# A change to a kernel

A Trainium2 kernel in Tile. Each change is traced through the code before it is run; then its result is given, and at the end why.

## The inputs

From the reference program:

~~~python
D_MODEL = 1024
BATCH = 1
SEQ = 256
DEPTH = 2
N_BRANCHES = 4
BRANCH_WIDTH = D_MODEL // N_BRANCHES
MOBA_HEADS = 4
MOBA_HEAD_DIM = BRANCH_WIDTH // MOBA_HEADS
MOBA_BLOCK = 256
MOBA_TOPK = 3
Q_BLOCK = 128
CONV_WIDTH = 3
POOL_WINDOWS = (2, 4, 8, 16)
POOL_GROUP = BRANCH_WIDTH // len(POOL_WINDOWS)
DIFF_HEADS = 4
DIFF_V_DIM = BRANCH_WIDTH // DIFF_HEADS
DIFF_QK_DIM = DIFF_V_DIM // 2
REL_BUCKETS = 32
REL_MAX_DIST = 128
N_ATTN_HEADS = MOBA_HEADS + DIFF_HEADS
N_MIX_SLICES = 10
W_IN_WIDTH = N_MIX_SLICES * BRANCH_WIDTH + N_BRANCHES * D_MODEL
D_FF_DENSE = 2816
N_EXPERTS = 8
TOP_K_EXPERTS = 2
D_FF_EXPERT = 3584
N_DENSE = (DEPTH + 1) // 2
N_MOE = DEPTH // 2
RMS_EPS = 1e-6
SUBLN_EPS = 1e-5
NEG_INF = -1e30
kernel_name = "hybrid_moba_conv_pool_diffattn_moe"
_drawn_inputs = setup_inputs
def setup_inputs(seed: int = 0) -> dict:
    key = jax.random.key(seed)
    ks = jax.random.split(key, 20)
    def nrm(k, shape, scale):
        return jax.random.normal(k, shape, jnp.float32) * scale
    return {
        "x": nrm(ks[0], (BATCH, SEQ, D_MODEL), 1.0),
        "bias_table": nrm(ks[1], (REL_BUCKETS, N_ATTN_HEADS), 0.5),
        "mix_norm_g": 1.0 + nrm(ks[2], (DEPTH, D_MODEL), 0.05),
        "w_in": nrm(ks[3], (DEPTH, D_MODEL, W_IN_WIDTH), D_MODEL ** -0.5),
        "conv_w": nrm(ks[4], (DEPTH, CONV_WIDTH, BRANCH_WIDTH), CONV_WIDTH ** -0.5),
        "pool_w": nrm(ks[5], (DEPTH, len(POOL_WINDOWS), POOL_GROUP, POOL_GROUP), POOL_GROUP ** -0.5),
        "pool_scale": 1.0 + nrm(ks[6], (DEPTH, BRANCH_WIDTH), 0.1),
        "diff_lambda": nrm(ks[7], (DEPTH, 4, DIFF_QK_DIM), 0.1),
        "diff_subln_g": 1.0 + nrm(ks[8], (DEPTH, DIFF_V_DIM), 0.05),
        "branch_proj": nrm(ks[9], (DEPTH, N_BRANCHES, BRANCH_WIDTH, D_MODEL), BRANCH_WIDTH ** -0.5),
        "w_out": nrm(ks[10], (DEPTH, D_MODEL, D_MODEL), D_MODEL ** -0.5),
        "ffn_norm_g": 1.0 + nrm(ks[11], (DEPTH, D_MODEL), 0.05),
        "dense_w1": nrm(ks[12], (N_DENSE, D_MODEL, D_FF_DENSE), D_MODEL ** -0.5),
        "dense_w3": nrm(ks[13], (N_DENSE, D_MODEL, D_FF_DENSE), D_MODEL ** -0.5),
        "dense_w2": nrm(ks[14], (N_DENSE, D_FF_DENSE, D_MODEL), D_FF_DENSE ** -0.5),
        "moe_router": nrm(ks[15], (N_MOE, D_MODEL, N_EXPERTS), D_MODEL ** -0.5),
        "moe_w1": nrm(ks[16], (N_MOE, N_EXPERTS, D_MODEL, D_FF_EXPERT), D_MODEL ** -0.5),
        "moe_w3": nrm(ks[17], (N_MOE, N_EXPERTS, D_MODEL, D_FF_EXPERT), D_MODEL ** -0.5),
        "moe_w2": nrm(ks[18], (N_MOE, N_EXPERTS, D_FF_EXPERT, D_MODEL), D_FF_EXPERT ** -0.5),
        "final_norm_g": 1.0 + nrm(ks[19], (D_MODEL,), 0.05),
    }
def setup_inputs(seed=0):
    import zlib
    import numpy as np
    out = dict(_drawn_inputs(seed))
    spreads = {}
    factors = {}
    for name, (base, spread) in spreads.items():
        noise = np.random.default_rng([zlib.crc32(name.encode()), seed]).standard_normal(out[name].shape)
        drawn = base * np.exp(spread * noise) if base else spread * noise
        out[name] = __import__('jax').numpy.asarray(drawn.astype(out[name].dtype))
    for name, factor in factors.items():
        out[name] = (out[name] * factor).astype(out[name].dtype)
    return out
~~~

## The kernel

This version passes the check below. Parts that the changes do not touch are left out, as marked.

~~~python
import math
from contextlib import ExitStack
import numpy as np
import concourse.bass as bass
import concourse.tile as tile
from concourse import mybir
F32 = mybir.dt.float32
F32R = mybir.dt.float32r
BF16 = mybir.dt.bfloat16
I32 = mybir.dt.int32
U32 = mybir.dt.uint32
AF = mybir.ActivationFunctionType
# ... lines 13 to 16 left out
P = 128
D = 1024
S = 256
KC = D // P
NT = S // P
DEPTH = 2
BW = 256
FF = 2816
NE = 8
# ... lines 26 to 34 left out
WARM = 36
RAW_BUFS = 3
SPLIT_BUFS = 3
RAW2_BUFS = 8
FINE = 20
# ... lines 40 to 57 left out
def _buckets():
# ... lines 59 to 63 left out
    oh = np.zeros((NBUCKET + 1, EXT), np.float32)
    for m in range(EXT):
        dist = 255 - m
# ... lines 67 to 74 stand in the diff
        self.nsplit = 0
        self.ntake = 0
    def load(self, n=1):
        for _ in range(n):
            if self.nraw == len(self.specs):
                return
            ap = self.specs[self.nraw]
            pool, tag = self.raws[self.nraw % len(self.raws)]
# ... lines 83 to 89 stand in the diff
            self.nraw += 1
    def start(self, parts):
        t, a = self.made[self.nsplit]
        hi = self.sp.tile([P, 2048], F32R, name="whi", tag="whi")
        lo = self.sp.tile([P, 2048], F32R, name="wlo", tag="wlo")
        n = 2048 // parts
        self.open = t, a, hi, lo, [slice(q * n, (q + 1) * n) for q in range(parts)]
    def high(self, q):
        t, a, hi, lo, cols = self.open
        self.nc.scalar.copy(out=hi[:, cols[q]], in_=t[:, cols[q]])
    def low(self, q):
        t, a, hi, lo, cols = self.open
        self.nc.vector.tensor_sub(lo[:, cols[q]], t[:, cols[q]], hi[:, cols[q]])
    def done(self):
        t, a, hi, lo, cols = self.open
        self.open = None
        self.made[self.nsplit] = (hi.rearrange("p (a b) -> p a b", a=a), lo.rearrange("p (a b) -> p a b", a=a))
        self.nsplit += 1
        self.load(self.nsplit + len(self.raws) - self.nraw)
# ... lines 109 to 115 stand in the diff
        if self.open is None:
            return
        for q in range(len(self.open[4])):
            self.low(q)
        self.done()
    def split(self, parts=1):
        self.begin(parts)
        self.finish()
    def ahead(self, n, parts=1):
        while self.nsplit < min(self.ntake + n, len(self.specs)):
            self.split(parts)
    def take(self, look=2, parts=1):
        self.ahead(1 + look, parts)
        r = self.made[self.ntake]
        self.made[self.ntake] = None
        self.ntake += 1
        return r
def trunk(tc, x, bias_table, mix_norm_g, w_in, conv_w, pool_w, pool_scale, diff_lambda, diff_subln_g,
          branch_proj, w_out, ffn_norm_g, dense_w1, dense_w3, dense_w2, moe_router, moe_w1, moe_w3,
          moe_w2, final_norm_g, identity, consts, mconsts, onehot, out):
    nc = tc.nc
    ctx = ExitStack()
    with ctx:
        ctx.enter_context(tc.manual_schedule())
        cp = ctx.enter_context(tc.tile_pool(name="cp", bufs=1))
# ... lines 141 to 144 left out
        rawp = ctx.enter_context(tc.tile_pool(name="rawp", bufs=RAW_BUFS))
        spl = ctx.enter_context(tc.tile_pool(name="spl", bufs=SPLIT_BUFS))
        np_ = ctx.enter_context(tc.tile_pool(name="np", bufs=2))
        hp = ctx.enter_context(tc.tile_pool(name="hp", bufs=1))
        sm = ctx.enter_context(tc.tile_pool(name="sm", bufs=4))
        def wk(name="wk"):
            return ps.tile([P, 512], F32, name=name, tag="wk")
# ... lines 152 to 154 left out
        def mm3(o, lhs, rhs, first, last):
            mm(o, lhsT=lhs[0], rhs=rhs[0], start=first, stop=False)
            mm(o, lhsT=lhs[0], rhs=rhs[1], start=False, stop=False)
            mm(o, lhsT=lhs[1], rhs=rhs[0], start=False, stop=last)
# ... lines 159 to 169 stand in the diff
        for l in range(DEPTH):
            specs += [win_spec(l, mix_cols[n]) for n in mix_names]
            for b in branch_order:
                gates = [win_spec(l, 10 * BW + b * D + j * 256) for j in range(4)]
                proj = [branch_proj[l, b].rearrange("(k p) n -> p k n", p=P)]
                specs += proj + gates if b == branch_order[-1] else gates + proj
            wo = w_out[l].rearrange("(k p) n -> p k n", p=P)
            specs += [wo[:, 4 * k:4 * k + 4, n * 512:(n + 1) * 512] for n in range(2) for k in range(2)]
            if l % 2 == 0:
                j = l // 2
                up = [[w[j].rearrange("(k p) n -> p k n", p=P)[:, :, u * 256:(u + 1) * 256] for u in range(FF // 256)]
                      for w in (dense_w1, dense_w3)]
                dn = [dense_w2[j, u * 256:(u + 1) * 256, :].rearrange("(k p) n -> p k n", p=P) for u in range(FF // 256)]
                for u in range(FF // 256 + 1):
                    if u < FF // 256:
# ... lines 185 to 191 stand in the diff
        onesb = cp.tile([P, P], BF16, name="onesb")
# ... lines 193 to 200 stand in the diff
        nc.sync.dma_start(out=vrow[32:40, :], in_=final_norm_g.rearrange("(k p) -> k p", p=P))
        st.load(RAW_BUFS)
# ... lines 203 to 207 left out
        rt = cp.tile([P, KC, NE], F32, name="rt")
# ... lines 209 to 225 left out
        upperb = cp.tile([P, P], BF16, name="upperb")
# ... lines 227 to 231 left out
        sg = cp.tile([P, DEPTH], F32, name="sg")
        neglam = cp.tile([P, DEPTH], F32, name="neglam")
        bias = pre.tile([P, 8, S], F32, name="bias")
        def new_ss():
            return sm.tile([P, 2], F32, name="ss", tag="ss")
        def split_pair(pool, shape, tag, bufs=None):
            return (pool.tile(shape, F32R, name=tag + "h", tag=tag + "h", bufs=bufs),
                    pool.tile(shape, F32R, name=tag + "l", tag=tag + "l", bufs=bufs))
        def keep_warm(n):
            pt = wk("kw")
            for _ in range(n):
                mm(pt[:, 0:P], lhsT=onesb, rhs=onesb, start=True, stop=True)
        def spread(row, pt):
            for k in range(4):
                mm(pt[:, k * P:(k + 1) * P], lhsT=ident[0:40, row + k:row + k + 1].to_broadcast([40, P]), rhs=vrow,
                   start=True, stop=True)
        def sumsq(t, n, ss, guard=True):
            junk = np_.tile([P, 512], BF16, name="junk", tag="junk", bufs=1)
            nc.scalar.activation(out=junk, in_=xs[:, t, n * 512:(n + 1) * 512], func=AF.Square,
                                 accum_out=ss[:, n:n + 1])
            if n == 0 and guard:
                add_eps(ss)
        def add_eps(ss):
            nc.vector.tensor_scalar_add(ss[:, 0:1], ss[:, 0:1], D * RMS_EPS)
        def rstd(ss, r=None):
            v = sm.tile([P, 1], F32, name="v", tag="v")
            nc.vector.tensor_scalar(out=v, in0=ss[:, 1:2], scalar1=ss[:, 0:1], scalar2=1.0 / D, op0=ALU.add,
                                    op1=ALU.mult)
            if r is None:
                r = sm.tile([P, 1], F32, name="r", tag="r")
# ... lines 262 to 271 stand in the diff
                c = slice((4 * b + k) * P, (4 * b + k + 1) * P)
                mm(pt[:, k * P:(k + 1) * P], lhsT=xs[:, t, c], rhs=dg, start=True, stop=True)
            return pt
        def residual(t, n, pt):
            o = xs[:, t, n * 512:(n + 1) * 512]
            nc.vector.tensor_add(o, o, pt)
        class Norm:
            def __init__(self, row, tag):
                self.row = row
                self.hT = split_pair(hp, [P, KC, S], tag)
                self.ss = [new_ss() for _ in range(NT)]
                self.dg = [None] * NT
                self.h = {}
            def part(self, t, n):
# ... lines 286 to 293 stand in the diff
                pt = norm_rows(t, self.dg[t], b)
                g = vecs[:, self.row + 4 * b:self.row + 4 * b + 4].unsqueeze(2).to_broadcast([P, 4, P])
                h = pre.tile([P, 4, P], F32, name="h32", tag="h32", bufs=4)
                nc.vector.tensor_mul(h, pt.rearrange("p (k t) -> p k t", k=4), g)
                copy_act(self.hT[0][self.part_of(t, b)], h)
                self.h[t, b] = h
# ... lines 300 to 335 stand in the diff
            ext = mx.tile([8, EXT], F32, name="ext", tag="lg", bufs=2)
            nc.vector.tensor_copy(out=ext, in_=pe_[0:8, 0:EXT])
            scr = dp.tile([8, EXT], F32, name="scr")
            nc.gpsimd.dma_start(out=scr, in_=ext)
            hk = mx.tile([P, 8, S], F32, name="hk", tag="mg")
# ... lines 341 to 343 left out
        def setup_bias2(hk):
            for q in range(4):
                pb = wk("pb")
                mm(pb, lhsT=cmx[:, M_J:M_J + P], rhs=hk[:, 2 * q:2 * q + 2, :], start=True, stop=True)
                nc.vector.tensor_copy(out=bias[:, 2 * q:2 * q + 2, :], in_=pb.rearrange("p (h s) -> p h s", h=2))
        def setup_lam(mx):
            pv = wk("pv")
            nc.tensor.transpose(pv[:, 0:18], vrow2, ident[0:18, 0:18])
# ... lines 352 to 356 left out
            nc.vector.tensor_mul(rt, rt, vecs[:, r0:r0 + 8].unsqueeze(2).to_broadcast([P, KC, NE]))
            pr = mx.tile([P, DEPTH, 2, 32], F32, name="pr", tag="lg", bufs=2)
            nc.vector.tensor_mul(pr, dl[:, :, 0:4:2, :], dl[:, :, 1:4:2, :])
            sl = sm.tile([P, DEPTH, 2], F32, name="sl", tag="sl", bufs=1)
            nc.vector.tensor_reduce(out=sl, in_=pr, axis=AX.X, op=ALU.add)
            el = sm.tile([P, DEPTH, 2], F32, name="el", tag="el", bufs=1)
            nc.scalar.activation(out=el, in_=sl, func=AF.Exp)
# ... lines 364 to 388 stand in the diff
            def scores(q, k, os_, kk, c, h):
                maps = len(os_)
# ... lines 391 to 393 left out
                lgs, pts, out_ = [], [], []
                cols = ((0, P, P), (P, P + S, 0))
                for o in os_:
# ... lines 397 to 399 left out
                    pts.append(pt)
                for m in range(maps):
                    lg = mx.tile([P, P + S], F32, name="lg", tag="lg", bufs=2)
                    for t, (c0, c1, b0) in enumerate(cols):
                        nc.vector.tensor_tensor_reduce(out=lg[:, c0:c1], in0=pts[m][:, c0:c1], in1=bias[:, h, b0:S],
                                                       scale=-1.0, scalar=3.0e38, op0=ALU.add, op1=ALU.min,
                                                       accum_out=nm[:, m, t:t + 1])
                    lgs.append(lg)
                for m in range(maps):
                    p = mx.tile([P, P + S], F32, name="p", tag="p", bufs=3)
                    for t, (c0, c1, b0) in enumerate(cols):
                        nc.scalar.activation(out=p[:, c0:c1], in_=lgs[m][:, c0:c1], func=AF.Exp, scale=-1.0,
                                             bias=nm[:, m, t:t + 1], accum_out=sx[:, m, t:t + 1])
                    out_.append(p)
                return out_, rs, sx
            def transposed(p):
                pt = acc("tp")
                nc.tensor.transpose(pt[:, 0:P], p[:, 0:P], ident)
# ... lines 418 to 480 left out
                    on = mx.tile([P, 512], F32, name="on", tag="s2")
# ... lines 482 to 516 left out
            def pool_mm():
# ... lines 518 to 523 left out
                y[2] = split_pair(mx, [P, 2, S], "yc")
# ... lines 525 to 530 left out
            def conv():
                cv = mx.tile([P, 2, S], F32, name="cv", tag="t2", bufs=5)
# ... lines 533 to 536 left out
                        nc.vector.scalar_tensor_tensor(out=cv[:, c, :], in0=upad[:, c, i:i + S], scalar=w[i],
                                                       in1=cv[:, c, :], op0=ALU.mult, op1=ALU.add)
                u["cv"] = cv
# ... lines 540 to 546 stand in the diff
                    if f is not None:
                        f()
                st.ahead(3)
            a_steps = []
            for i in range(6):
                s = []
                s.append((lambda h=i: a_S(h)) if i < 4 else None)
                if 0 <= i - 1 < 4:
                    s.append(lambda h=i - 1: a_T(h))
                if 0 <= i - 2 < 4:
                    s.append(lambda h=i - 2: a_V(h))
                a_steps.append(s)
            d_steps = []
            for i in range(6):
                s = []
                s.append((lambda h=i: d_S(h)) if i < 4 else None)
                if 0 <= i - 1 < 4:
                    s.append(lambda h=i - 1: d_T(h))
                if 0 <= i - 2 < 4:
                    s.append(lambda h=i - 2: d_V(h))
# ... lines 567 to 577 stand in the diff
                    pt = proj_T(w)
                    p3 = pt.rearrange("p (c s) -> p c s", c=2)
                    if name == "pc":
                        copy_act(ppad[:, :, 16:], p3)
                        after.append(pool_sums)
                    elif name == "cb":
                        nc.vector.tensor_mul(upad[:, :, 2:], p3, u["xb"])
                        after.append(conv)
                    elif name == "bb":
                        cv = u["cv"]
                        nc.vector.tensor_mul(cv, p3, cv)
                        y[1] = split_pair(mx, [P, 2, S], "yb")
                        copy_act(y[1][0], cv)
                        nc.vector.tensor_sub(y[1][1], cv, y[1][0])
                        after.append(pool_mm)
                    else:
# ... lines 594 to 610 stand in the diff
                pt = wk("bp")
                for g in range(2):
                    c = slice((2 * j + g) * P, (2 * j + g + 1) * P)
                    for k in range(2):
                        mm3(pt[:, g * S:(g + 1) * S], (w[0][:, k, c], w[1][:, k, c]),
                            (y[b][0][:, k, :], y[b][1][:, k, :]), k == 0, k == 1)
                return pt
            def gate():
                w = st.take(0)
                pt = proj_T(w)
                g = mx.tile([P, 512], F32, name="tg", tag="t2", bufs=5)
# ... lines 622 to 625 left out
            for bi, b in enumerate(branch_order[:-1]):
                tg = []
                for j in range(4):
                    tg.append(gate())
                    step()
                w = st.take(0)
# ... lines 632 to 638 left out
                step()
# ... lines 640 to 643 left out
            for j in range(4):
                pt = branch(b, w, j)
                o = mx.tile([P, 512], F32, name="pj", tag="t2", bufs=5)
                copy_act(o, pt)
                pj.append(o)
            step()
            mT = split_pair(hp, [P, KC, S], mtag)
            def merged(j):
                dst, hi, lo = mg_at(mg, j), mg_at(mT[0], j), mg_at(mT[1], j)
# ... lines 653 to 655 left out
            for j in range(4):
# ... lines 657 to 660 left out
                if j < 3:
                    step()
                merged(j)
            step()
            return mT
        def out_proj(mT, nxt, early):
            def block(pt, w2, t, ks):
                c = slice(t * P, (t + 1) * P)
                for k in ks:
                    w = w2[k // 4]
                    mm3(pt, (mT[0][:, k, c], mT[1][:, k, c]), (w[0][:, k % 4, :], w[1][:, k % 4, :]),
                        k == 0, k == KC - 1)
            hooks = []
            for n in range(2):
                w2 = [st.take(0), st.take(0)]
# ... lines 676 to 681 stand in the diff
                        block(pt, w2, t, (k,))
# ... lines 683 to 690 stand in the diff
                        st.ahead(1)
                    if n == 0 and t == 1:
# ... lines 693 to 710 stand in the diff
                f = slice(n * 512, (n + 1) * 512)
                gp = gT[i]
# ... lines 713 to 730 stand in the diff
                    for t in range(NT):
                        for n in range(2):
                            down(i - 1, w, t, n)
                    st.ahead(3)
            wl = [st.take(0), st.take(0)]
            for n in range(2):
                for q in range(2):
# ... lines 738 to 753 stand in the diff
                self.hn = hp.tile([P, NT, D], F32, name="hn", tag=tag + "h")
                self.ss = [new_ss() for _ in range(NT)]
                one = dict(bufs=1)
                self.r = sm.tile([P, NT], F32, name="rr", tag="rr", **one)
                self.lp = sm.tile([P, NT, NE], F32, name="lp", tag="lp", **one)
                self.lg = sm.tile([P, NT, NE], F32, name="lgr", tag="lgr", **one)
                self.m8 = sm.tile([P, NT, 8], F32, name="m8", tag="m8", **one)
                self.i8 = sm.tile([P, NT, 8], U32, name="i8", tag="i8", **one)
                self.fi = sm.tile([P, NT, 2], F32, name="fi", tag="fi", **one)
                self.oh = [sm.tile([P, NT, NE], F32, name=f"oh{q}", tag=f"oh{q}", **one) for q in range(2)]
                self.mkb = sm.tile([P, NT, NE], BF16, name="mkb", tag="mkb", **one)
                self.po = sm.tile([P, NT, NE], F32, name="po", tag="po", **one)
                self.sel = None
            def rows(self, t, ns=range(2)):
                for n in ns:
                    f = slice(n * 512, (n + 1) * 512)
                    nc.vector.scalar_tensor_tensor(out=self.hn[:, t, f], in0=xs[:, t, f], scalar=self.r[:, t:t + 1],
                                                   in1=self.gb[n], op0=ALU.mult, op1=ALU.mult)
            def turn(self, t, n):
                pt = wk("xt")
                for k in range(4):
                    c = slice((4 * n + k) * P, (4 * n + k + 1) * P)
                    nc.tensor.transpose(pt[:, k * P:(k + 1) * P], xs[:, t, c], ident)
                xT = self.mp.tile([P, 4, P], F32, name="xT", tag="g", bufs=2)
                for q in range(2):
                    copy_act(xT[:, 2 * q:2 * q + 2, :], pt[:, q * S:(q + 1) * S].rearrange("p (k t) -> p k t", k=2))
                self.xT = xT
            def logits(self, t, n, row=None):
                pl = wk("pl")
# ... lines 783 to 816 left out
            def part(self, t, n):
                sumsq(t, n, self.ss[t])
                if n == 0:
                    if t == NT - 1:
                        nc.vector.tensor_mul(self.hn[:, t, 0:512], xs[:, t, 0:512], self.gb[0])
                    return [(2, lambda: self.turn(t, 0)), (4, lambda: self.logits(t, 0))]
                rstd(self.ss[t], self.r[:, t:t + 1])
                def settle():
                    self.choose(t)
                    self.rows(t)
                def position():
                    self.place(t, (0,))
                    self.placed(t)
                    self.select((0, 1), 0, range(t, t + 1))
                return [(2, lambda: self.turn(t, 1)), (4, lambda: self.logits(t, 1)), (5, settle), (7, position)]
            def gather(self, ga, b, t):
# ... lines 833 to 849 stand in the diff
                rstd(self.ss[t], self.r[:, t:t + 1])
                self.gather(ga, 1, 0)
                self.logits(t, 1, True)
                nc.scalar.activation(out=self.hn[:, t, f], in_=self.hn[:, t, f], func=AF.Copy, scale=self.r[:, t:t + 1])
                for q in range(2, 4):
                    mst.high(q)
                self.place(t, (0,))
                self.gather(ga, 2, 0)
                self.choose(t)
                self.place(t, (1,))
                self.gather(ga, 3, 0)
                self.placed(t)
                self.select((0, 1), 0, range(t, t + 1))
                for q in range(2, 4):
                    mst.low(q)
                mst.done()
                for b in range(4):
                    self.gather(ga, b, t)
        def moe(l, mp, xtag, mst, route):
# ... lines 869 to 873 left out
            gt = s_("gt", [P, NT, NE])
# ... lines 875 to 917 left out
            def up(xg, q):
                pt = wk("up")
                c = slice(q * P, (q + 1) * P)
                for z in range(2):
                    w = mst.take()
                    for k in range(4):
                        kk = 4 * z + k
                        mm3(pt, (xg[z][:, 0, k, c], xg[z][:, 1, k, c]), (w[0][:, k, :], w[1][:, k, :]),
                            kk == 0, kk == KC - 1)
                return pt
# ... lines 928 to 932 left out
            def g_T(g):
# ... lines 934 to 936 left out
                gp = split_pair(mp, [P, 512], "gT", bufs=2)
# ... lines 938 to 940 left out
            def down(yp, gp, i, w, z, ns=range(2)):
                for k in range(2):
                    q = 2 * z + k
                    c = slice(q * P, (q + 1) * P)
                    for n in ns:
                        f = slice(n * 512, (n + 1) * 512)
                        mm3(yp[n], (gp[0][:, c], gp[1][:, c]), (w[0][:, k, f], w[1][:, k, f]),
                            i == 0 and q == 0, i == NB - 1 and q == 3)
# ... lines 949 to 971 left out
            for e in range(NE):
                for i in range(NB):
                    if i == 0:
                        yps[e] = [acc("y0"), acc("y1")]
                    pa = up(xg, e % 2)
                    if e == 0 and i == 2:
                        gates()
                    if prev is not None:
                        gp = g_T(prev[2])
                    pb = up(xg, e % 2)
# ... lines 982 to 1031 left out
                            t_ = mst.raws[0][0].tile([P, 2048], F32, name="raw", tag="raw")
# ... lines 1033 to 1046 left out
                        t_ = mst.raws[0][0].tile([P, 2048], F32, name="raw", tag="raw")
# ... lines 1048 to 1073 left out
            ss = [new_ss() for _ in range(NT)]
# ... lines 1075 to 1096 left out
            copy_act(y1, yp[1])
            for t in range(NT):
                sumsq(t, 0, ss[t], False)
            for t in range(NT):
                nc.vector.tensor_mul(xt[:, t, 0:512], xs[:, t, 0:512], gb[0])
            for t in range(NT):
                add_eps(ss[t])
            sc = []
            for t in range(NT):
                pt = wk("sc")
                mm(pt, lhsT=sT[e][:, t, :].bitcast(F32), rhs=y1, start=True, stop=True)
                sc.append(pt)
            rs = []
            for t in range(NT):
                o = xs[:, t, 512:1024]
                nc.vector.scalar_tensor_tensor(out=o, in0=sc[t], scalar=gt[:, t, e:e + 1], in1=o,
                                               op0=ALU.mult, op1=ALU.add)
                sumsq(t, 1, ss[t])
            for t in range(NT):
                rs.append(rstd(ss[t]))
            for t in range(NT):
                nc.scalar.activation(out=xt[:, t, 0:512], in_=xt[:, t, 0:512], func=AF.Copy, scale=rs[t])
                nc.vector.scalar_tensor_tensor(out=xt[:, t, 512:1024], in0=xs[:, t, 512:1024], scalar=rs[t],
                                               in1=gb[1], op0=ALU.mult, op1=ALU.mult)
                for n in range(2):
                    f = slice(n * 512, (n + 1) * 512)
                    nc.sync.dma_start(out=out[0, t * P:(t + 1) * P, f], in_=xt[:, t, f])
        hk = [None]
        tags = ("hA", "hB")
# ... lines 1126 to 1140 stand in the diff
                      tc.tile_pool(name="mp", bufs=1) as mp):
                    gb = []
                    for n in range(2):
                        pt = wk("gb")
                        spread(16 + 8 * l + 4 * n, pt)
                        gb.append(mp.tile([P, 512], F32, name="gb", tag=("gTh", "gTl")[n], bufs=2))
                        copy_act(gb[n], pt)
                    msp = []
                    NB = FE // 512
                    work = [(e, i) for e in range(NE) for i in range(NB)]
                    for n in range(len(work) + 1):
                        if n < len(work):
                            e, i = work[n]
                            for w_ in (moe_w1, moe_w3):
                                wv = w_[j, e].rearrange("(k p) n -> p k n", p=P)
                                msp += [wv[:, 4 * z:4 * z + 4, i * 512:(i + 1) * 512] for z in range(2)]
                        if n > 0:
                            e, i = work[n - 1]
                            wv = moe_w2[j, e, i * 512:(i + 1) * 512, :].rearrange("(k p) n -> p k n", p=P)
                            if n == len(work):
# ... lines 1161 to 1167 stand in the diff
                    moe(l, mp, there, mst, route)
_INS = ["x", "bias_table", "mix_norm_g", "w_in", "conv_w", "pool_w", "pool_scale", "diff_lambda", "diff_subln_g",
        "branch_proj", "w_out", "ffn_norm_g", "dense_w1", "dense_w3", "dense_w2", "moe_router", "moe_w1", "moe_w3",
        "moe_w2", "final_norm_g"]
def kernel(**inputs):
# ... lines 1173 to 1176 left out
    named = [(n, np.ascontiguousarray(inputs[n])) for n in _INS] + [("identity", np.eye(P, dtype=np.float32)), ("consts", _consts()), ("mconsts", _mixer_consts()), ("onehot", _buckets())]
    for name, a in named:
        arrays[f"in_{name}_dram"] = a
        args.append(nc.dram_tensor(f"in_{name}_dram", a.shape, mybir.dt.from_np(a.dtype), kind="ExternalInput").ap())
    args.append(nc.dram_tensor("out_0_dram", (1, S, D), F32, kind="ExternalOutput").ap())
# ... lines 1182 to 1185 left out
~~~

## The check

Each version is built for the chip and then run in the instruction-level simulator with its race detector on. The run must end, and the outputs must be finite and agree with the reference within bounds. A version can fail by a data race, a semaphore race, a deadlock, NaN or inf, wrong values, a read of memory that it has not written, or a refusal by the build. The simulator fills memory that was never written with NaN and refuses most reads of bytes that still belong to an earlier tile. Tile gives a tile its slot at its first write; tiles of one tag take their slots in the order in which the code first writes them, while other ready work may be reordered; a deadlock over slots is found when the kernel is built.

## Change 1, to the kernel above

~~~diff
--- before.py
+++ after.py
@@ -67,8 +67,8 @@
         oh[b[dist] if dist >= 0 else NBUCKET, m] = 1.0
     return oh
 class Stream:
-    def __init__(self, nc, split_pool, specs, raws, fine=0):
-        self.nc, self.sp, self.specs, self.raws, self.fine = nc, split_pool, specs, raws, len(specs) - fine
+    def __init__(self, nc, split_pool, specs, raws, fine=()):
+        self.nc, self.sp, self.specs, self.raws, self.fine = nc, split_pool, specs, raws, fine
         self.made = []
         self.open = None
         self.nraw = 0
@@ -83,7 +83,7 @@
             a = ap.shape[1]
             t = pool.tile([P, 2048], F32, name="raw", tag=tag)
             tv = t.rearrange("p (a b) -> p a b", a=a)
-            step = 1 if self.nraw >= self.fine else a
+            step = max(1, a // 4) if self.nraw in self.fine else a
             for q in range(0, a, step):
                 self.nc.sync.dma_start(out=tv[:, q:q + step, :], in_=ap[:, q:q + step, :])
             self.made.append((t, a))
@@ -109,7 +109,7 @@
     def begin(self, parts=1):
         if self.open is not None or self.nsplit == len(self.specs):
             return
-        self.start(4 if self.nsplit >= self.fine else parts)
+        self.start(4 if self.nsplit in self.fine else parts)
         for q in range(len(self.open[4])):
             self.high(q)
     def finish(self):
@@ -159,11 +159,16 @@
         def copy_act(o, i):
             nc.scalar.copy(out=o, in_=i)
         xs = cp.tile([P, NT, D], F32, name="xs")
+        ident = cp.tile([P, P], F32, name="ident")
         for t in range(NT):
-            nc.sync.dma_start(out=xs[:, t, :], in_=x[0, t * P:(t + 1) * P, :])
+            for n in range(2):
+                f = slice(n * 512, (n + 1) * 512)
+                nc.sync.dma_start(out=xs[:, t, f], in_=x[0, t * P:(t + 1) * P, f])
+            if t == 0:
+                nc.sync.dma_start(out=ident, in_=identity)
         def win_spec(l, c0):
             return w_in[l].rearrange("(k p) n -> p k n", p=P)[:, :, c0:c0 + 256]
-        mix_names = ["qa", "ka", "va", "qd", "kd", "vd", "pc", "xb", "cb", "bb"]
+        mix_names = ["va", "vd", "qa", "ka", "qd", "kd", "pc", "xb", "cb", "bb"]
         mix_cols = {n: i * BW for i, n in enumerate(["qa", "ka", "va", "xb", "bb", "cb", "pc", "qd", "kd", "vd"])}
         branch_order = (2, 1, 0, 3)
         specs = []
@@ -185,7 +190,7 @@
                         specs += [up[0][u], up[1][u]]
                     if u > 0:
                         specs.append(dn[u - 1])
-        st = Stream(nc, spl, specs, [(rawp, "raw")] * RAW_BUFS)
+        st = Stream(nc, spl, specs, [(rawp, "raw")] * RAW_BUFS, range(2))
         cst = cp.tile([P, NCONST], F32, name="cst")
         mhalf = cp.tile([P, 8], F32, name="mhalf")
         nc.vector.memset(mhalf, -0.5)
@@ -193,8 +198,6 @@
         nc.vector.memset(onesb, 1.0)
         warm = cp.tile([P, 8], F32, name="warm")
         nc.scalar.activation(out=warm, in_=mhalf, func=AF.Square)
-        ident = cp.tile([P, P], F32, name="ident")
-        nc.sync.dma_start(out=ident, in_=identity)
         vrow = cp.tile([40, P], F32, name="vrow")
         nc.sync.dma_start(out=vrow[0:16, :], in_=mix_norm_g.rearrange("l (k p) -> (l k) p", p=P))
         nc.sync.dma_start(out=vrow[16:32, :], in_=ffn_norm_g.rearrange("l (k p) -> (l k) p", p=P))
@@ -262,10 +265,11 @@
             nc.gpsimd.tensor_tensor(out=r, in0=v, in1=mhalf[:, 0:1], op=ALU.pow)
             return r
         def norm_head(ss):
-            r = rstd(ss)
+            return diag(rstd(ss))
+        def diag(r):
             dg = pre.tile([P, P], F32, name="dg", tag="dg", bufs=2)
             nc.vector.tensor_scalar_mul(dg, ident, r)
-            return r, dg
+            return dg
         def norm_rows(t, dg, b):
             pt = wk("pt")
             for k in range(4):
@@ -286,8 +290,8 @@
                 sumsq(t, n, self.ss[t])
                 if n == 0:
                     return []
-                self.dg[t] = norm_head(self.ss[t])[1]
-                return [(5, lambda: self.high(t, 0)), (6, lambda: self.high(t, 1))]
+                self.dg[t] = norm_head(self.ss[t])
+                return [(4, lambda: self.high(t, 0)), (5, lambda: self.high(t, 1)), (6, lambda: self.low(t, 0))]
             def part_of(self, t, b):
                 return slice(None), slice(4 * b, 4 * b + 4), slice(t * P, (t + 1) * P)
             def high(self, t, b):
@@ -300,36 +304,56 @@
             def low(self, t, b):
                 o = self.part_of(t, b)
                 nc.vector.tensor_sub(self.hT[1][o], self.h.pop((t, b)), self.hT[0][o])
-            def close(self, t, n, pt):
+            def close(self, t, n, pt, st):
                 residual(t, n, pt)
-                for b in range(2):
-                    self.low(0, b)
-                self.part(t, n)
-            def last(self, st):
-                t = NT - 1
-                keep_warm(WARM)
-                for b in range(2):
-                    self.high(t, b)
-                for b in range(2):
-                    self.low(t, b)
-                st.ahead(3)
+                self.low(0, 1)
+                for q in range(1, 4):
+                    st.high(q)
+                sumsq(t, n, self.ss[t])
+                st.low(0)
+                r = rstd(self.ss[t])
+                st.low(1)
+                self.dg[t] = diag(r)
+                for q in range(2, 4):
+                    st.low(q)
+                st.done()
+            def first(self, st):
+                w, pts = [], []
+                for i in range(2):
+                    w.append(st.take(0))
+                    pts.append(wk("fi"))
+                    rows_N(pts[i], w[i], self.hT, 0)
+                    if i == 0:
+                        for b in range(2):
+                            self.high(1, b)
+                        for b in range(2):
+                            self.low(1, b)
+                st.ahead(1)
+                for i in range(2):
+                    rows_N(pts[i], w[i], self.hT, 1)
+                return pts
         nxt = Norm(0, "hA")
         for t in range(NT):
             for n in range(2):
                 nxt.part(t, n)
-        keep_warm(64)
+        keep_warm(50)
         pv = wk("pv")
         nc.tensor.transpose(pv[:, 0:32], vrow[0:32, :], ident[0:32, 0:32])
         nc.vector.tensor_copy(out=vecs[:, 0:32], in_=pv[:, 0:32])
-        for b in range(2):
-            for t in range(NT):
-                nxt.high(t, b)
-            if b == 0:
-                st.begin(2)
-            for t in range(NT):
-                nxt.low(t, b)
-        st.finish()
-        st.ahead(3)
+        st.start(4)
+        st.high(0)
+        nxt.high(0, 0)
+        st.low(0)
+        nxt.low(0, 0)
+        st.high(1)
+        nxt.high(0, 1)
+        st.low(1)
+        nxt.low(0, 1)
+        for q in range(2, 4):
+            st.high(q)
+            st.low(q)
+        st.done()
+        st.split()
         def setup_bias(mx, oh):
             pe_ = wk("pe")
             mm(pe_[0:8, 0:EXT], lhsT=tab, rhs=oh, start=True, stop=True)
@@ -364,25 +388,25 @@
             for l in range(DEPTH):
                 nc.vector.scalar_tensor_tensor(out=neglam[:, l:l + 1], in0=el[:, l, 1:2], scalar=-LAM_INIT[l],
                                                in1=el[:, l, 0:1], op0=ALU.add, op1=ALU.subtract)
-        def mixer(l, mx, hT, mtag):
+        def rows_T(pt, w, hT):
+            for g in range(2):
+                for k in range(KC):
+                    c = slice(g * P, (g + 1) * P)
+                    mm3(pt[:, g * S:(g + 1) * S], (w[0][:, k, c], w[1][:, k, c]),
+                        (hT[0][:, k, :], hT[1][:, k, :]), k == 0, k == KC - 1)
+        def rows_N(pt, w, hT, t):
+            for k in range(KC):
+                c = slice(t * P, (t + 1) * P)
+                mm3(pt[:, t * BW:(t + 1) * BW], (hT[0][:, k, c], hT[1][:, k, c]),
+                    (w[0][:, k, :], w[1][:, k, :]), k == 0, k == KC - 1)
+        def mixer(l, mx, nxt, mtag):
+            hT = nxt.hT
             if l == 0:
                 oh = mx.tile([NBUCKET + 1, EXT], F32, name="oh", tag="lg", bufs=2)
                 small_loads(oh)
             def proj_T(w):
                 pt = wk("pj")
-                for g in range(2):
-                    for k in range(KC):
-                        c = slice(g * P, (g + 1) * P)
-                        mm3(pt[:, g * S:(g + 1) * S], (w[0][:, k, c], w[1][:, k, c]),
-                            (hT[0][:, k, :], hT[1][:, k, :]), k == 0, k == KC - 1)
-                return pt
-            def proj_N(w):
-                pt = wk("pn")
-                for t in range(NT):
-                    for k in range(KC):
-                        c = slice(t * P, (t + 1) * P)
-                        mm3(pt[:, t * BW:(t + 1) * BW], (hT[0][:, k, c], hT[1][:, k, c]),
-                            (w[0][:, k, :], w[1][:, k, :]), k == 0, k == KC - 1)
+                rows_T(pt, w, hT)
                 return pt
             u = {}
             y = [None] * 4
@@ -540,7 +564,8 @@
             side = []
             def step():
                 now = side.pop(0) if side else []
-                st.begin()
+                if st.nsplit < st.ntake + SPLIT_BUFS:
+                    st.begin()
                 rest = [f() for f in now[:1] if f is not None]
                 st.finish()
                 for f in rest + now[1:]:
@@ -567,11 +592,12 @@
                 d_steps.append(s)
             d_steps.append([d_N])
             d_steps.append([None, d_NT])
+            begun = nxt.first(st)
             for name in mix_names:
-                w = st.take(0)
+                w = None if begun else st.take(0)
                 after = []
                 if name in ("va", "vd"):
-                    pt = proj_N(w)
+                    pt = begun.pop(0)
                     u[name] = mx.tile([P, NT, BW], F32, name=name, tag=name)
                     copy_act(u[name].rearrange("p t c -> p (t c)"), pt)
                 else:
@@ -594,17 +620,17 @@
                         u[name] = mx.tile([P, 2, S], F32, name=name, tag=name)
                         sc = {"qa": 64 ** -0.5, "qd": 32 ** -0.5}.get(name, 1.0)
                         nc.scalar.activation(out=u[name], in_=p3, func=AF.Copy, scale=sc)
-                if l == 0 and name == "va":
+                if l == 0 and name == "vd":
                     hk[0] = setup_bias(mx, oh)
                     after.append(lambda: setup_lam(mx))
-                if l == 0 and name == "vd":
+                if l == 0 and name == "kd":
                     setup_bias2(hk[0])
                 step()
                 for f in after:
                     f()
-                if name == ("vd" if l == 0 else "kd"):
+                if name == ("kd" if l == 0 else "ka"):
                     side += a_steps
-                if name == "vd":
+                if name == "kd":
                     side += d_steps
             mg = mx.tile([P, KC, S], F32, name="mg", tag="mg")
             def branch(b, w, j):
@@ -676,6 +702,9 @@
                 for t in range(NT):
                     pt = acc("wo")
                     for k in range(KC):
+                        if n == 1 and t == 1 and k == 4:
+                            early.start(4)
+                            early.high(0)
                         for kk, f in hooks:
                             if kk == k:
                                 f()
@@ -683,8 +712,8 @@
                     if n == 0 and t == 1:
                         st.ahead(2)
                     if n == 1 and t == 1:
-                        nxt.close(t, n, pt)
-                        break
+                        nxt.close(t, n, pt, early)
+                        return
                     residual(t, n, pt)
                     hooks = nxt.part(t, n)
                     if n == 0 and t == 0:
@@ -693,18 +722,14 @@
                         early.begin()
                     if n == 1 and t == 0:
                         early.finish()
-            nxt.last(early)
-        def dense_ffn(fp, hT, nxt):
+        def dense_ffn(fp, now, nxt):
+            hT = now.hT
             NU = FF // 256
             ya = [[acc("ya") for n in range(2)] for t in range(NT)]
             gT = [None] * NU
             def up(w):
                 pt = wk("ab")
-                for g in range(2):
-                    c = slice(g * P, (g + 1) * P)
-                    for k in range(KC):
-                        mm3(pt[:, g * S:(g + 1) * S], (w[0][:, k, c], w[1][:, k, c]),
-                            (hT[0][:, k, :], hT[1][:, k, :]), k == 0, k == KC - 1)
+                rows_T(pt, w, hT)
                 return pt
             def down(i, w, t, n):
                 c = slice(t * P, (t + 1) * P)
@@ -713,18 +738,33 @@
                 for k in range(2):
                     mm3(ya[t][n], (gp[0][:, k, c], gp[1][:, k, c]), (w[0][:, k, f], w[1][:, k, f]),
                         i == 0 and k == 0, i == NU - 1 and k == 1)
+            def g_split(g):
+                gp = split_pair(fp, [P, 2, S], "g", bufs=2)
+                gf = [z.rearrange("p c s -> p (c s)") for z in gp]
+                copy_act(gf[0], g)
+                nc.vector.tensor_sub(gf[1], g, gf[0])
+                return gp
+            def g_turn(g):
+                pt = wk("gt")
+                for t in range(NT):
+                    for c in range(2):
+                        nc.tensor.transpose(pt[:, c * S + t * P:c * S + (t + 1) * P],
+                                            g[:, t * S + c * P:t * S + (c + 1) * P], ident)
+                return g_split(pt)
             for i in range(NU):
-                pa = up(st.take(0))
+                begun = now.first(st) if i == 0 else None
+                pa = begun[0] if begun else up(st.take(0))
                 sl = fp.tile([P, 512], F32, name="sl", tag="sl", bufs=2)
                 nc.scalar.activation(out=sl, in_=pa, func=AF.Silu)
+                if i == 1:
+                    gT[0] = g_turn(rows)
                 st.ahead(3)
-                pb = up(st.take(0))
+                pb = begun[1] if begun else up(st.take(0))
                 nc.vector.tensor_mul(sl, sl, pb)
-                gp = split_pair(fp, [P, 2, S], "g", bufs=2)
-                gf = [z.rearrange("p c s -> p (c s)") for z in gp]
-                copy_act(gf[0], sl)
-                nc.vector.tensor_sub(gf[1], sl, gf[0])
-                gT[i] = gp
+                if begun:
+                    rows = sl
+                else:
+                    gT[i] = g_split(sl)
                 st.ahead(3)
                 if 0 < i < NU - 1:
                     w = st.take(0)
@@ -738,16 +778,18 @@
                     down(NU - 2 + q, wl[q], 0, n)
                 residual(0, n, ya[0][n])
                 nxt.part(0, n)
-            for q in range(2):
-                down(NU - 2 + q, wl[q], 1, 0)
+            for n in range(2):
+                down(NU - 2, wl[0], 1, n)
+            st.start(4)
+            st.high(0)
+            nxt.high(0, 0)
+            down(NU - 1, wl[1], 1, 0)
             residual(1, 0, ya[1][0])
             nxt.part(1, 0)
-            down(NU - 2, wl[0], 1, 1)
-            nxt.high(0, 0)
             nxt.high(0, 1)
+            nxt.low(0, 0)
             down(NU - 1, wl[1], 1, 1)
-            nxt.close(1, 1, ya[1][1])
-            nxt.last(st)
+            nxt.close(1, 1, ya[1][1], st)
         class Route:
             def __init__(self, l, mp, gb, tag):
                 self.mp, self.gb = mp, gb
@@ -833,17 +875,13 @@
                 for k in (2 * b, 2 * b + 1):
                     mm(ga[b][:, (k % 2) * S:(k % 2 + 1) * S], lhsT=self.hn[:, t, k * P:(k + 1) * P],
                        rhs=self.sel[:, t, :, :], start=t == 0 and k % 2 == 0, stop=t == NT - 1 and k % 2 == 1)
-            def close(self, t, n, pt):
-                self.pt = pt
-            def last(self, mst):
-                t = NT - 1
+            def close(self, t, n, pt, mst):
                 f = slice(0, 512)
                 self.ga = ga = [acc("ga") for _ in range(4)]
-                mst.start(4)
-                residual(t, 1, self.pt)
-                for q in range(2):
-                    mst.high(q)
-                    mst.low(q)
+                residual(t, 1, pt)
+                mst.low(0)
+                mst.high(1)
+                mst.low(1)
                 self.gather(ga, 0, 0)
                 sumsq(t, 1, self.ss[t])
                 self.turn(t, 1)
@@ -1126,15 +1164,14 @@
         for l in range(DEPTH):
             here, there = tags[l % 2], tags[1 - l % 2]
             with tc.tile_pool(name=f"mx{l}", bufs=1) as mx:
-                mT = mixer(l, mx, nxt.hT, there)
+                mT = mixer(l, mx, nxt, there)
             j = l // 2
             if l % 2 == 0:
                 with tc.tile_pool(name=f"fp{l}", bufs=1) as fp:
-                    nxt = Norm(16 + 8 * l, here)
-                    out_proj(mT, nxt, st)
-                    hT = nxt.hT
+                    now = Norm(16 + 8 * l, here)
+                    out_proj(mT, now, st)
                     nxt = Norm(8 * (l + 1), there)
-                    dense_ffn(fp, hT, nxt)
+                    dense_ffn(fp, now, nxt)
             else:
                 prec.close()
                 with (tc.tile_pool(name="raw2", bufs=RAW2_BUFS, reuse_waits="tile") as raw2,
@@ -1161,7 +1198,8 @@
                                 msp += [wv[:, :, z * 512:(z + 1) * 512] for z in range(2)]
                             else:
                                 msp += [wv[:, 2 * z:2 * z + 2, :] for z in range(2)]
-                    mst = Stream(nc, spl, msp, [(raw2, "raw")] * RAW2_BUFS + [(hp, here + "l")] + [(rawp, "raw")] * RAW_BUFS, FINE)
+                    mst = Stream(nc, spl, msp, [(raw2, "raw")] * RAW2_BUFS + [(hp, here + "l")] + [(rawp, "raw")] * RAW_BUFS,
+                                 range(len(msp) - FINE, len(msp)))
                     mst.load(len(mst.raws))
                     route = Route(l, mp, gb, here)
                     out_proj(mT, route, mst)
~~~

### Trace

1. Hunks in order.
- `Stream.__init__`, `load`, `begin`: `fine` becomes a container; fine loads step `max(1, a // 4)`.
- `xs` loaded in 512-column halves; `ident` load moved up.
- `mix_names` now starts "va", "vd".
- `st` gets `range(2)`.
- `norm_head` returns `dg` only; new `diag` (tag dg, bufs 2).
- `Norm.part` hooks 4, 5, 6; `close` interleaves stream work; `last` replaced by `first` (tags wk, whi/wlo, h32).
- Prologue: manual `st.start(4)`, tile 0 only, `st.split()`.
- `rows_T`, `rows_N` hoisted; `mixer` takes `nxt`.
- `step` guards `begin`; mixer uses `begun`; bias and side triggers move.
- `out_proj`: `early.start(4)` at k == 4, `return` after `close`.
- `dense_ffn`: `first`, `g_turn`, `g_split`, new tail.
- `Route.close` absorbs `last`; caller renames; `mst` fine range.

2. Fine loads. Specs 0 and 1 have a = 8, step 2, four DMAs of 512 columns, matching the `start(4)` parts. The MoE specs have a = 4, giving step 1; a = 2 gives max(1, 0) = 1. Every column is loaded, as before.

3. Split slots. Tags whi and wlo have 3 slots, so split j needs the readers of spec j−3 finished. With (nsplit, ntake): prologue `done` gives (1,0), `split` (2,0). In `first`, `take(0)` is `ahead(1)`: no split, ntake reaches 2. `st.ahead(1)` splits spec 2 into the third slot while specs 0 and 1 still have the `rows_N(..., 1)` readers to come; three live pairs fit. Step after "va": 3 < 5, `begin` splits spec 3 into the slot of spec 0, whose readers are all written; `ahead(3)` reaches (5,2), spec 4 reusing the slot of spec 1. Step after "vd": 5 < 5 is false, `finish` returns on `open is None`. At "qa": take gives ntake 3, begin gives 6. The steady state nsplit = ntake + 3 is restored.

4. Does "vd" take a weight wrongly? At "va" `begun` holds two tiles, w = None, pop; at "vd" it holds one, w = None, pop; at "qa" it is empty and `take` returns spec 2, which is "qa" since `specs` follows `mix_names`. The order agrees.

5. Who writes hT before `first` reads it? Prologue: `nxt.high(0,0)`, `low(0,0)`, `high(0,1)`, `low(0,1)` cover tile 0. `rows_N(…, 0)` reads only `c = 0:128`. `high(1,b)` and `low(1,b)` come before `rows_N(…, 1)`; `dg[1]` comes from the `part` loop. h32 has 4 slots and at most 2 or 3 are live.

6. PSUM in `first`. pts[0] and pts[1] stay live across two `wk("pt")` tiles of `norm_rows`: pts[0], pt, pt, pts[1] in write order. If wk had fewer than 3 slots, the second pt would need the slot of pts[0]; with exactly 3, pts[1] would need it, while pts[0] is read only after `first` returns, a cycle. With 4 or more slots it fits. The definition of `ps` is left out. The dense FFN holds four `acc("ya")` tiles, and PSUM has 8 banks by the Trainium skill, PSUM — Partial Sum Buffer, so 4 wk slots are possible; the passing dense loop does not fix the number. The printed lines show no cycle. In `dense_ffn` after `first`: silu reads pts[0], the mul reads pts[1]; at i = 1 `up`, then "gt", then pb rotate freely.

7. Accumulation flags. In each pts tile the t = 0 group closes before the t = 1 group starts with `start=True`. That start clears bits over the bank but keeps data, and columns 0:256 are finished. The groups of pts[0] and pts[1] are separate tiles. Values survive.

8. Bias ordering, layer 0. `setup_bias` at "vd", `setup_bias2` at "kd", and `a_steps` are queued after the step at "kd", so `a_S` reads `bias` afterwards. Layer 1 queues `a_steps` after "ka", when qa, ka, va exist; `d_steps` after "kd", with vd present. Steps before `y[0]` is needed: 14 side entries; layer 0 has pc, xb, cb, bb (4), then 5 per branch. Branch 0 is third: 4+5+5+4 = 18 steps precede it, and 19 precede branch 3. In the old code the count was identical, since "vd" stood sixth as "kd" does now.

9. `out_proj`, layer 0, early = st. Entry (n+3, n). n = 0 takes two: ntake n+2. `ahead(1)` nothing; after t = 1 `ahead(2)` gives n+4 (slot of n+1, read out), `early.begin()` starts n+4, needing slot n+1+... corrected: split n+3 uses the slot of n, split n+4 that of n+1; both have all readers written. n = 1: `take(0)` calls `ahead(1)` with nsplit n+4, ntake n+2 then n+3: no split. `early.finish()` gives n+5. At t = 1, k = 4, `start(4)` opens n+5 in the slot of n+2, which is `w2[0]`, read for k < 4 only, all written. `close` runs high 1..3, low 0..3, `done`: (n+6, n+4), two ready for `first`. There `ahead(1)` after two takes splits n+6 into the slot of n+3, finished.

10. Hooks. `part(0,1)` returns hooks run in the n = 1, t = 1 loop: high(0,0), high(0,1), low(0,0); `close` adds low(0,1). `close` omits `add_eps`, but `part(1,0)` already ran `sumsq` with n == 0 and added it. `dg[1]` is set before `first`. For `Route`, `start(4)` and `high(0)` now come from the loop, and `close` supplies low 0, high 1, low 1, then the printed 2..3 and `done`. `w2` comes from `st`, which shares `spl`; the slot is again that of `w2[0]`, since the old code opened the same split one position later.

11. `g_turn`. `rows` is token-major: column t*256 + f. The transpose of `g[:, t*S + c*P : …]` lands at c*S + t*P, the [feature, c, token] layout that `down` reads. `rows` (sl, bufs 2) is read at i = 1 before the i = 2 tile reuses its slot. `g_split` reads PSUM: the scalar copy, then `tensor_sub` with one PSUM input, ordered by `gf[0]`. Tag g order is gT[0], gT[1]; `down(0)` follows. fp32 transposes with start into one bank overwrite without accumulating.

12. Dense streaming. i = 0: after `first`, (m+3, m+2); `ahead(3)` splits up to m+5 after all `rows_N` are written. Tail: two takes leave (p+3, p+2), where wl are p, p+1, and p+2 is split. `st.start(4)` opens p+3 in the slot of wl[0], whose last readers `down(NU-2, wl[0], 1, n)` now both precede it. `close` completes it, leaving two ready for layer 1's `first`. The group for ya[1][n] still ends on i = NU−1. `nxt.high(0,0)` uses `dg[0]` from `part(0,1)`.

13. Forecast. Stream counts, hT coverage, layouts and flags all close. The riskiest new access is `early.start(4)` at k == 4 reusing the slot of `w2[0]`, closed by `w = w2[k // 4]`. The wk slot demand of four rests on a line left out, so no fault follows from the printed code. A pass is expected.

Verdict before the run: it passes the check (chance of passing: 77 in 100).

### Result

The version passed the check.

## Why change 1 passed

A near version deadlocked:

~~~text
DeadlockException: Deadlock detected!
Tile whi_6651 (needed by I-6653, InstTensorCopy from kernel.py::99) is waiting for a slot of tag 'whi' (without tag= or offset=, a tile's tag is its name) of pool 'spl' (bufs=3); all of that tag's slots are held by whi_6470, whi_6531, whi_6590.
Tile raw_6699 (needed by I-6700, InstDMACopy from kernel.py::88) is waiting for a slot of tag 'raw' (without tag= or offset=, a tile's tag is its name) of pool 'rawp' (bufs=3); all of that tag's slots are held by raw_6474, raw_6695, raw_6697.
If the tiles on a line above must be live at the same time, raise bufs= for their tag or give some of them another tag.
[cut]
~~~

From that version to this one (the hunks that bear on the fault; 7 others are left out):

~~~diff
--- before.py
+++ after.py
@@ -571,5 +565,6 @@
             def step():
                 now = side.pop(0) if side else []
-                st.begin()
+                if st.nsplit < st.ntake + SPLIT_BUFS:
+                    st.begin()
                 rest = [f() for f in now[:1] if f is not None]
                 st.finish()
@@ -598,14 +593,14 @@
             d_steps.append([d_N])
             d_steps.append([None, d_NT])
-            begun = nxt.first(st, lambda pt, w, t: rows_T(pt, w, hT, t * P, (t + 1) * P))
+            begun = nxt.first(st)
             for name in mix_names:
                 w = None if begun else st.take(0)
                 after = []
                 if name in ("va", "vd"):
-                    pt = proj_N(w)
+                    pt = begun.pop(0)
                     u[name] = mx.tile([P, NT, BW], F32, name=name, tag=name)
                     copy_act(u[name].rearrange("p t c -> p (t c)"), pt)
                 else:
-                    pt = begun.pop(0) if begun else proj_T(w)
+                    pt = proj_T(w)
                     p3 = pt.rearrange("p (c s) -> p c s", c=2)
                     if name == "pc":
~~~

The weakest place was the three-slot tag `whi`. `first` takes two weights at once, so the second name has `w = None if begun` and takes nothing, yet it still calls `step()`. Counted as (nsplit, ntake), `first` leaves (3, 2) and the first step reaches (5, 2).

The rule comes from the code and the message: with `SPLIT_BUFS = 3`, a split may open only while nsplit < ntake + 3, or it asks for a slot whose readers are written later. The line `if st.nsplit < st.ntake + SPLIT_BUFS:` finds 5 < 5 false and skips `begin`. The kernel before the change needed no guard, because a take preceded each step.

The near version calls `st.begin()` bare. It reaches (6, 2) and stays four ahead at every later step of that mixer. Its message shows that state: whi_6651 waits while whi_6470, whi_6531 and whi_6590 hold all three slots. The message names no weights. The four are likely the `wo` specs of layer 1: raw_6474 is likely the last load of `st`, kept until whi_6651 is written, and raw_6695, raw_6697 and raw_6699 are likely the `rawp` tiles of `mst.load`. The edge that closes the cycle is not named. The build found the deadlock, so no program resulted. The passing version was not run on a chip.

The trace in hindsight. Step 6 is false in its slot count, and step 13 repeats it as a demand of four. A tile takes a free slot of its tag at its first write, each `pt` is free again once `tensor_mul(h, ...)` has read it, and pts[1] is first written after both, so `first` needs two `wk` slots, not four. Step 9 first names the slot of n+1 for `ahead(2)` and corrects it in place to the slot of n. Step 3 decided it: "5 < 5 is false" is the guard whose absence gave the near deadlock, although step 13 ranked `early.start(4)` as the riskiest access. Step 6 rested on the left-out definition of `ps`; the pass settles that `wk` has enough slots for `first`. Step 8 rested partly on left-out lines for the use of `y`; its counts 14, 18 and 19 recount correctly. Step 10 argued the `Route` slot from the old code; a direct count agrees, since the second `mst` split takes the slot of `w2[0]`.

To carry over. When a change makes a prefetching stream take several tiles at one point and none at the next, count splits against takes at every call that opens a split, and check that the lead, together with the tiles already taken whose readers are still to come, never exceeds the tag's `bufs`.
